# A change to a kernel

A Trainium2 kernel in Tile. Each change is traced through the code before it is run; then its result is given, and at the end why.

## The inputs

From the reference program:

~~~python
D_MODEL = 1024
BATCH = 1
SEQ = 256
DEPTH = 1
ATTN_HEADS = 8
HEAD_DIM = 64
ATTN_W = ATTN_HEADS * HEAD_DIM
MOBA_BLOCK = 256
MOBA_TOPK = 3
Q_CHUNK = 64
POOL_GROUPS = 4
POOL_GROUP_W = 128
POOL_W = POOL_GROUPS * POOL_GROUP_W
POOL_WINDOWS = (2, 4, 8, 16)
NUM_BUCKETS = 32
MAX_DISTANCE = 128
D_FF = 2816
CONV_W = 3
EPS = 1e-6
IN_W = 3 * ATTN_W + POOL_W + 2 * D_MODEL
DEPTH_2 = 2
N_MIXERS = 2
A_Q_HEADS = D_MODEL // HEAD_DIM
A_KV_HEADS = A_Q_HEADS // 4
A_GROUP = A_Q_HEADS // A_KV_HEADS
WINDOW = 128
B_HEADS = D_MODEL // HEAD_DIM
BLOCK = 128
REL_BUCKETS = 32
REL_MAX_DIST = 128
FORGET_BIAS_INIT = 2.0
N_A_LAYERS = (DEPTH_2 + 1) // 2
N_B_LAYERS = DEPTH_2 // 2
A_IN = (A_Q_HEADS + 2 * A_KV_HEADS) * HEAD_DIM
B_IN = 3 * B_HEADS * HEAD_DIM + B_HEADS
_drawn_inputs = setup_inputs
def setup_inputs(seed=0):
    out = dict(first_inputs(seed))
    for name, value in second_inputs(seed + 1).items():
        if name != "x":
            out[name + "_2"] = value
    return out
def setup_inputs(seed=0):
    import zlib
    import numpy as np
    out = dict(_drawn_inputs(seed))
    spreads = {}
    factors = {'ada_b': 3.575,
     'norm1_g': 8.0,
     'q_norm_g': 8.0,
     'k_norm_g': 8.0,
     'rel_bias': 8.0,
     'pool_scale': 8.0,
     'w_branch_attn': 6.409,
     'norm2_g': 8.0,
     'conv_b': 8.0,
     'norm_g_2': 7.436,
     'swa_q_g_2': 8.0,
     'swa_k_g_2': 8.0,
     'swa_sink_2': 64.0,
     'fox_b_f_2': 28.769,
     'fox_q_g_2': 8.0,
     'fox_k_g_2': 8.0}
    for name, (base, spread) in spreads.items():
        noise = np.random.default_rng([zlib.crc32(name.encode()), seed]).standard_normal(out[name].shape)
        drawn = base * np.exp(spread * noise) if base else spread * noise
        out[name] = __import__('jax').numpy.asarray(drawn.astype(out[name].dtype))
    for name, factor in factors.items():
        out[name] = (out[name] * factor).astype(out[name].dtype)
    return out
~~~

## The kernel

This version passes the check below. Parts that the changes do not touch are left out, as marked.

~~~python
from collections import deque
from contextlib import ExitStack
import numpy as np
import concourse.bass as bass
from concourse import mybir
F32 = mybir.dt.float32
F32R = mybir.dt.float32r
AF = mybir.ActivationFunctionType
ALU = mybir.AluOpType
AX = mybir.AxisListType
P = 128
S = 256
D = 1024
KT = 8
# ... lines 15 to 22 left out
_SM = [
    ("c", 8), ("c2", 8), ("adab", 48), ("adab2", 144), ("n1g", 8), ("n2g", 8), ("ng2", 48),
    ("qg", 1), ("kg", 1), ("sqg", 1), ("skg", 1), ("fqg", 1), ("fkg", 1), ("psc", 4),
    ("cw", 132), ("cb", 44), ("sink", 16), ("fb", 1), ("poolw", 512), ("rb", 8), ("rb2", 16),
]
_CS = [("ident", 128), ("flip", 128), ("tri", 256), ("mask", 256), ("inv", 64)]
_OH = 766
def _cols(spec):
    at, out = 0, {}
    for n, w in spec:
        out[n] = (at, at + w)
        at += w
    return out, at
SMC, NSM = _cols(_SM)
CSC, NCS = _cols(_CS)
class K:
    def __init__(self, ctx, tc, a, out):
# ... lines 40 to 50 left out
        self.ps = ep("ps", space=PS)
# ... lines 52 to 55 left out
        self.n_prep = 0
        self.n_unit = 0
        self.used = 0
        self.ready = deque()
        self.side = deque()
        self.pairs = deque()
        self.n_done = 0
# ... lines 63 to 68 stand in the diff
        self.mods = {}
    def add_w(self, src, cols, cuts):
        self.items.append(dict(kind="w", src=src, cols=cols, cuts=cuts))
    def add_ada(self, pair, k, mode):
        self.items.append(dict(kind="ada", src=self.a["ada1" if pair < 3 else "ada2"][pair if pair < 3 else pair - 3, k],
                               cols=2048, pair=pair, k=k, mode=mode))
    def pump(self):
        while self.n_dma < len(self.items) and (self.n_dma < RING or self.items[self.n_dma - RING].get("done")):
            it = self.items[self.n_dma]
            if self.n_dma in self.hooks:
                self.hooks.pop(self.n_dma)()
            t = self.wr.tile([P, 2048], F32, name=f"w{self.n_dma}", tag="w")
# ... lines 81 to 87 stand in the diff
        it = self.items[self.n_prep]
# ... lines 89 to 94 stand in the diff
            self.pump()
            return True
        if self.n_unit >= self.used + UNITS:
            return False
        j = it.setdefault("at", 0)
        lo_c, hi_c = it["cuts"][j], it["cuts"][j + 1]
        n = hi_c - lo_c
        hi = self.sp.tile([P, 1024], F32R, name=f"h{self.n_unit}", tag="uh")
# ... lines 103 to 127 stand in the diff
            self.credit -= 1
            self.side_step()
    def side_step(self):
        while self.side:
            try:
                next(self.side[0])
                return True
# ... lines 135 to 137 left out
    def aux_step(self):
        for g in list(self.aux):
            if next(g, self) is self:
                self.aux.remove(g)
    def flush_side(self):
        while self.aux or self.side:
            self.aux_step()
            self.side_step()
    def soon(self, g):
        if next(g, self) is not self:
            self.aux.append(g)
    def run_deferred(self, now=False):
        todo, self.deferred = self.deferred, []
        for it in todo:
            it[0] -= 1
            if it[0] < 0 or now:
                it[1]()
            else:
                self.deferred.append(it)
    def sm(self, name, j=0, w=1):
        lo = SMC[name][0] + j
        return self.smt[:, lo : lo + w]
    def cs(self, name, lo=0, hi=None):
        b, e = CSC[name]
        return self.cst[:, b + lo : e if hi is None else b + hi]
    def ptile(self, tag, bufs=1, cols=512, name=None):
        return self.ps.tile([P, cols], F32, name=name or tag, tag=tag, bufs=bufs)
    def mm(self):
        t = self.ps.tile([P, 2, 512], F32, name="mm", tag="mm", bufs=2)
        return t[:, :, :S], [t[:, 0, :S], t[:, 1, :S]]
    def mm_wide(self):
        t = self.ps.tile([P, 2, 512], F32, name="mm", tag="mm", bufs=2)
        return t, [t[:, 0, :W1], t[:, 1, :W1]]
    def wtile(self, shape, tag, bufs, dt=F32):
        return self.wk.tile(shape, dt, name=tag, tag=tag, bufs=bufs)
# ... lines 173 to 177 left out
        self.nc.vector.tensor_tensor(lo, src, hi.bitcast(F32), op=ALU.subtract)
    def ada(self, it):
        self.run_deferred(it["k"] == 0)
        nc, p, k = self.nc, it["pair"], it["k"]
        st = self.pair.setdefault(p, dict(acc=False, pe=None, part=False, n=0))
# ... lines 183 to 216 left out
    def ada_done(self, p):
        nc = self.nc
        st = self.pair[p]
# ... lines 220 to 231 left out
        bias = self.sm("adab", p * 16, 16) if p < 3 else self.sm("adab2", (p - 3) * 16, 16)
# ... lines 233 to 254 left out
    def square(self, n):
        nc = self.nc
        sq = self.wtile([P, S], "sq", 3)
# ... lines 258 to 271 left out
    def fresh(self, key):
# ... lines 273 to 276 left out
        self.hs = [(hh[:, n], hl[:, n]) for n in range(KT)]
        b = self.mods[key + ("b",)].unsqueeze(2).broadcast_to([P, KT, 2])
        nc.scalar.copy(hh[:, :, S:], b)
        nc.vector.tensor_tensor(hl[:, :, S:], b, hh[:, :, S:].bitcast(F32), op=ALU.subtract)
    def warm(self):
        self.nc.scalar.activation(self.junk, self.ones[:, :1], AF.Abs_reciprocal_sqrt)
    def rstd(self):
        nc = self.nc
        eps = 1024 * EPS
        ss = self.ptile("S", 2)[:, :S]
        nc.tensor.matmul(ss, self.ones, self.nacc, start=True, stop=True)
        y = self.wtile([P, S], "ny", 1)
        nc.scalar.activation(y, ss, AF.Abs_reciprocal_sqrt, bias=self.eps)
        t = self.wtile([P, S], "nu", 1)
# ... lines 291 to 294 left out
    def norm(self, y, lo=0, hi=KT):
        nc = self.nc
        a, b = self.mods[self.key + ("a",)], self.mods[self.key + ("b",)]
        ts = {}
        for n in range(lo, hi + 1):
            if n < hi:
                ts[n] = self.wtile([P, S], "nt", 3)
                nc.vector.scalar_tensor_tensor(ts[n], self.x[n], a[:, n : n + 1], y, op0=ALU.mult, op1=ALU.mult)
                nc.scalar.activation(self.hs[n][0][:, :S], ts[n], AF.Identity, bias=b[:, n : n + 1])
            if n > lo:
                m = n - 1
                nc.vector.scalar_tensor_tensor(self.hs[m][1][:, :S], ts[m], b[:, m : m + 1], self.hs[m][0][:, :S].bitcast(F32),
                                               op0=ALU.add, op1=ALU.subtract)
        self.h = [(u[:, :S], v[:, :S]) for u, v in self.hs]
    def first(self, i):
        self.run_deferred()
        wide, outs = self.mm_wide()
        if i == 0:
            self.prep(1)
        self.ws(outs, self.hs[:4], stop=False)
        hi, lo, n = self.unit()
# ... lines 316 to 321 stand in the diff
            self.quiet = False
        z = self.wtile([P, 2, S], "qn", 2)
        bw = self.wtile([P, 2], "bw", 2)
        self.nc.vector.tensor_copy(bw, wide[:, :, S])
        self.nc.vector.tensor_tensor(z, wide[:, :, :S], self.y.unsqueeze(1).broadcast_to([P, 2, S]), op=ALU.mult)
        return z, bw
    def ws(self, outs, xs, start=True, stop=True, wide=256, unit=None, base=0, used=1):
        hi, lo, n = unit or self.unit()
        rows = n // wide
        assert rows == len(xs)
        for r in range(rows):
            xh, xl = xs[r]
            for j, o in enumerate(outs):
                c = r * wide + base + j * P
                a, z = start and r == 0, stop and r == rows - 1
                self.nc.tensor.matmul(o, hi[:, c : c + P], xh, start=a, stop=False)
                self.nc.tensor.matmul(o, hi[:, c : c + P], xl, start=False, stop=False)
                self.nc.tensor.matmul(o, lo[:, c : c + P], xh, start=False, stop=z)
            if r == rows - 1:
                self.used += used
            self.tick(stop and r == rows - 1)
    def xs(self, outs, xs, start=True, stop=True):
        hi, lo, n = self.unit()
        rows = n // 256
        for r in range(rows):
            xh, xl = xs[r]
            wh, wl = hi[:, r * 256 : r * 256 + 256], lo[:, r * 256 : r * 256 + 256]
            for j, o in enumerate(outs):
                t = slice(j * P, j * P + P)
# ... lines 351 to 354 left out
            if r == rows - 1:
                self.used += 1
            self.tick(stop and r == rows - 1)
    def proj(self, how):
        self.run_deferred()
        both, outs = self.mm()
        how(outs, self.h[:4], stop=False)
        how(outs, self.h[4:], start=False)
        return both
    def ffn(self, gate, after, conv=False):
# ... lines 365 to 367 left out
        for i in range(FT):
            if i < 2:
                self.soon((self.conv_act if conv else self.act)(i, gh(i), *self.first(i)))
            else:
                self.soon((self.conv_act if conv else self.act)(i, gh(i), self.proj(self.ws)))
        for j in range(4):
            _, outs = self.mm()
            us = [4, 4, 4, 4, 3, 3]
            at = 0
            for n, u in enumerate(us):
                if n % 2 == 0:
                    self.run_deferred()
                xs = [gh(at + q) for q in range(u)]
                at += u
# ... lines 382 to 391 stand in the diff
            nc.scalar.activation(s, z[:, 0], AF.Silu, bias=bw[:, 0:1])
        yield
        if bw is None:
            nc.vector.tensor_tensor(s, s, z[:, 1], op=ALU.mult)
        else:
            nc.vector.scalar_tensor_tensor(s, z[:, 1], bw[:, 1:2], s, op0=ALU.add, op1=ALU.mult)
        yield
        nc.scalar.copy(dst[0], s)
        yield
        nc.vector.tensor_tensor(dst[1], s, dst[0].bitcast(F32), op=ALU.subtract)
    def conv_act(self, i, dst, z, bw=None):
        nc = self.nc
        if bw is not None:
            for j in range(2):
                nc.scalar.activation(z[:, j], z[:, j], AF.Identity, bias=bw[:, j : j + 1])
# ... lines 407 to 413 stand in the diff
        for j in range(2):
            w = self.sm("cw", 3 * (j * FT + i), 3)
            for d in (1, 2):
                nc.vector.scalar_tensor_tensor(ys[j][:, d:], z[:, j, : S - d], w[:, 2 - d : 3 - d], ys[j][:, d:],
                                               op0=ALU.mult, op1=ALU.add)
        yield
        yield
        yield
        s, v = ys
        nc.scalar.activation(s, s, AF.Silu)
        yield
        nc.vector.tensor_tensor(s, s, v, op=ALU.mult)
        yield
        nc.scalar.copy(dst[0], s)
        yield
        nc.vector.tensor_tensor(dst[1], s, dst[0].bitcast(F32), op=ALU.subtract)
    def resid(self, outs, j, gate):
        g = self.mods[gate]
        for i in range(2):
            n = 2 * j + i
            self.nc.vector.scalar_tensor_tensor(self.x[n], outs[i], g[:, n : n + 1], self.x[n], op0=ALU.mult, op1=ALU.add)
    def to_norm(self, key):
        def f(j):
            if j == 0:
                self.fresh(key)
            if j == 1:
                self.warm()
            for n in (2 * j, 2 * j + 1):
                self.square(n)
            for n in (2 * j, 2 * j + 1):
                self.factor(n)
# ... lines 445 to 448 left out
    def qk(self, both, dst, gains, then=None, by="ident"):
        nc = self.nc
        sq = self.wtile([P, 2, 256], "qn", 2)
        nc.scalar.activation(sq, both, AF.Square)
        yield
        r = self.wtile([P, 8], "r8", 2)
        nc.vector.tensor_reduce(r, sq.rearrange("p t (h d) -> p (t h) d", d=64), axis=AX.X, op=ALU.add)
        nc.vector.tensor_scalar(r, r, 64 * EPS, None, op0=ALU.add)
        nc.gpsimd.tensor_tensor(r, r, self.mhalf, op=ALU.pow)
        yield
        yield
        yield
        qn = self.wtile([P, 2, 256], "qn", 2)
        for t in range(2):
            nc.vector.tensor_tensor(qn[:, t].rearrange("p (h d) -> p h d", d=64), both[:, t].rearrange("p (h d) -> p h d", d=64),
                                    r[:, 4 * t : 4 * t + 4].unsqueeze(2).broadcast_to([P, 4, 64]), op=ALU.mult)
        yield
        yield
        yield
        yield
        ps = self.ptile("T")
        for j in range(2):
            for t in range(2):
                nc.tensor.transpose(ps[:, j * 256 + t * P : j * 256 + t * P + P], qn[:, t, j * P : j * P + P], self.cs(by))
        for d, g in zip(dst, gains):
            nc.scalar.activation(d, ps.rearrange("p (j s) -> p j s", j=2), AF.Identity, scale=g)
        if then is not None:
            then()
    def attend(self, pairs):
        self.pairs.extend(pairs)
# ... lines 479 to 504 stand in the diff
            self.side_step()
        while self.aux:
            self.aux_step()
    def scores(self, pr):
        nc = self.nc
        pr["s"] = []
        for i in range(2):
            ps = self.ptile("S", 2)
            nc.tensor.matmul(ps[:, 0:128], pr["qT"][:, 0:128], pr["kz"][i][:, 0:128], start=True, stop=True, skip_group_check=True)
            nc.tensor.matmul(ps[:, 128:384], pr["qT"][:, 128:256], pr["kz"][i], start=True, stop=True, skip_group_check=True)
# ... lines 515 to 527 stand in the diff
            pr["p"].append(p)
            if sink is not None:
                nc.vector.tensor_scalar(st[:, 2, i], st[:, 0, i], self.sm("sink", sink[i]), None, op0=ALU.add)
        for i, p in enumerate(pr["p"]):
            for j, c in enumerate((slice(0, 128), slice(128, 384))):
                nc.scalar.activation(p[:, c], p[:, c], AF.Exp, bias=st[:, 0, i, j : j + 1], scale=-1.0, accum_out=st[:, 1, i, j : j + 1])
        if sink is not None:
            nc.scalar.activation(st[:, 2], st[:, 2], AF.Exp)
    def scale(self, pr):
        nc = self.nc
        st = pr["st"]
        if pr.get("sink") is not None:
            nc.vector.tensor_tensor(st[:, 1], st[:, 1], st[:, 2], op=ALU.add)
        nc.vector.reciprocal(st[:, 1], st[:, 1])
        for i, p in enumerate(pr["p"]):
            nc.vector.tensor_scalar(p[:, 0:128], p[:, 0:128], st[:, 1, i, 0:1], None, op0=ALU.mult)
            nc.vector.tensor_scalar(p[:, 128:384], p[:, 128:384], st[:, 1, i, 1:2], None, op0=ALU.mult)
    def turn(self, pr, i):
        nc = self.nc
        p = pr["p"][i]
        ps = self.ptile("T")
        for j in range(3):
            nc.tensor.transpose(ps[:, j * P : j * P + P], p[:, j * P : j * P + P], self.cs(pr["by"]))
        pt = self.wtile([P, 384], "pt", 2)
        nc.scalar.copy(pt, ps[:, :384])
        pr.setdefault("pt", []).append(pt)
    def values(self, pr):
        nc = self.nc
        o = self.ptile("O")
        for i in range(2):
            nc.tensor.matmul(o[64 * i : 64 * i + 64, 0:256], pr["v"][i][:, 0], pr["pt"][i][:, 0:256],
                             start=True, stop=False, skip_group_check=True)
        for i in range(2):
            nc.tensor.matmul(o[64 * i : 64 * i + 64, 128:256], pr["v"][i][:, 1], pr["pt"][i][:, 256:384],
                             start=False, stop=True, skip_group_check=True)
        self.split(*pr["dst"], o[:, :S])
# ... lines 564 to 566 left out
        ps = self.ptile("T")
# ... lines 568 to 576 left out
    def setup(self):
# ... lines 578 to 598 left out
        for i in range(2):
            t = cp.tile([P, 8, 32], F32, name=f"crep{i}")
            nc.vector.tensor_copy(t, self.cact[:, 8 * i : 8 * i + 8].unsqueeze(2).broadcast_to([P, 8, 32]))
            self.crep.append(t)
        self.nsink = cp.tile([P, 16], F32, name="nsink")
        nc.vector.tensor_scalar(self.nsink, self.sm("sink", 0, 16), -1.0, None, op0=ALU.mult)
        self.kg = {}
        for n in ("kg", "skg", "fkg"):
            t = cp.tile([P, 2], F32, name=f"{n}2")
            nc.vector.memset(t, 0.0)
            for i in range(2):
                q = slice(64 * i, 64 * i + 64)
                nc.vector.tensor_scalar(t[q, i : i + 1], self.sm(n)[q], 8.0, None, op0=ALU.mult)
            self.kg[n] = t
# ... lines 613 to 617 left out
    def biases(self):
        self.scr1 = self.toeplitz(self.sm("rb", 0, 8), 33, self.oh[:, 0:383], "scr1")
        self.scr2 = self.toeplitz(self.sm("rb2", 0, 16), 33, self.oh[:, 383:766], "scr2")
    def block1_mixer(self, key, gate, after):
        nc = self.nc
        ar1 = self.ar.tile([P, 16, S], F32R, name="b1b", tag="ar1")
        at = [(ar1[:, 2 * i], ar1[:, 2 * i + 1]) for i in range(4)]
        pl = [(ar1[:, 8 + 2 * i], ar1[:, 9 + 2 * i]) for i in range(4)]
        ar2 = self.ar.tile([P, 16, S], F32, name="b1c", tag="ar2")
        for g in range(2):
            qT, v = ar2[:, 8 * g : 8 * g + 2], ar2[:, 8 * g + 6 : 8 * g + 8]
            kz = [ar2[:, 8 * g + 2 + 2 * s : 8 * g + 4 + 2 * s] for s in range(2)]
            self.rate = 0.5
            self.soon(self.qk(self.proj(self.xs), [qT], [self.sm("qg")], by="flip"))
            self.soon(self.qk(self.proj(self.xs), kz, [self.kg["kg"][:, s : s + 1] for s in range(2)]))
            if g == 0:
                self.biases()
                ar0 = self.ar.tile([P, 16, S], F32, name="b1a", tag="ar0")
                sga, sgp, bt = ar0[:, 0:8], ar0[:, 8:16], ar0[:, 8:16]
                self.load_bias(bt, self.scr1, 8)
            self.tokens(v)
            pairs = []
            for j in range(2):
                hs = [4 * g + 2 * j + s for s in range(2)]
# ... lines 642 to 651 stand in the diff
            outs = self.proj(self.ws)
            self.soon(self.pool(outs, i, ext, pl))
        self.rate = 1.0
        for i in range(4):
            outs = self.proj(self.ws)
            if i == 0:
                self.flush_side()
            nc.scalar.activation(sga[:, 2 * i : 2 * i + 2], outs, AF.Sigmoid)
        for i in range(4):
            outs = self.proj(self.ws)
            nc.scalar.activation(sgp[:, 2 * i : 2 * i + 2], outs, AF.Sigmoid)
        self.flush_side()
        mt = self.ar.tile([P, 2, 8, S], F32R, name="b1m", tag="ar2")
        m = [(mt[:, 0, i], mt[:, 1, i]) for i in range(8)]
        for ch in range(2):
            for src, gt in ((at, sga), (pl, sgp)):
                for np_ in range(2):
                    self.run_deferred()
                    both, outs = self.mm()
                    self.ws(outs, src)
                    n = slice(ch * 4 + np_ * 2, ch * 4 + np_ * 2 + 2)
                    nc.vector.tensor_tensor(gt[:, n], both, gt[:, n], op=ALU.mult)
                    if gt is sgp:
                        nc.vector.tensor_tensor(sga[:, n], sga[:, n], sgp[:, n], op=ALU.add)
                        self.split(mt[:, 0, n], mt[:, 1, n], sga[:, n])
        self.mix_out(m, gate, after, 0)
    def pool(self, outs, i, ext, pl):
        nc = self.nc
        for j in range(2):
            g = 2 * i + j
            w = POOL_WINDOWS[g]
            pt = self.wtile([P, S], "nt", 3)
            nc.scalar.copy(pt, outs[:, j])
            nc.scalar.copy(ext[0][:, 16:], outs[:, j])
            cur, d = 0, 1
            while d < w:
                nc.vector.tensor_tensor(ext[1 - cur][:, 16:], ext[cur][:, 16:], ext[cur][:, 16 - d : 16 - d + S], op=ALU.add)
                cur, d = 1 - cur, 2 * d
            e = ext[cur]
            z = self.wtile([P, S], "ny", 1)
            nc.vector.scalar_tensor_tensor(z, e[:, 16:], 1.0 / w, pt, op0=ALU.mult, op1=ALU.subtract)
            f = self.wtile([P, 16], "f16", 2)
            nc.vector.tensor_tensor(f, e[:, 16:32], self.cs("inv", 16 * g, 16 * g + 16), op=ALU.mult)
            nc.vector.tensor_tensor(z[:, :16], f, pt[:, :16], op=ALU.subtract)
            yield
            yield
            yield
            ps = self.ptile("T")
            nc.tensor.matmul(ps[:, :S], self.sm("poolw", 128 * g, 128), z, start=True, stop=True)
            t = self.wtile([P, S], "nu", 1)
            nc.scalar.activation(t, ps[:, :S], AF.Identity, scale=self.sm("psc", g))
            self.split(*pl[g], t)
            yield
    def tokens(self, v):
        self.nc.scalar.copy(v, self.proj(self.xs))
    def turned(self, i, then):
        nc = self.nc
        z, bw = self.first(i)
        def rest():
            for j in range(2):
                nc.scalar.activation(z[:, j], z[:, j], AF.Identity, bias=bw[:, j : j + 1])
            yield
            yield
            ps = self.ptile("T").rearrange("p (t c) -> p t c", t=2)
            for j in range(2):
                for t in range(2):
                    nc.tensor.transpose(ps[:, t, j * P : j * P + P], z[:, j, t * P : t * P + P], self.cs("ident"))
            yield from then(ps)
        self.soon(rest())
    def keep(self, v):
        def f(ps):
            self.nc.scalar.copy(v, ps)
            yield
# ... lines 725 to 755 stand in the diff
        ar1 = self.ar.tile([P, 16, S], F32R, name="swaa", tag="ar1")
        at = [(ar1[:, 2 * i], ar1[:, 2 * i + 1]) for i in range(8)]
        ar2 = self.ar.tile([P, 16, S], F32, name="swac", tag="ar2")
# ... lines 759 to 768 stand in the diff
                kv = [2 * (i // 2) + s for s in range(2)]
# ... lines 770 to 779 stand in the diff
        x = self.wtile([P, S], "ny", 1)[:16]
        nc.scalar.activation(x, o[:16], AF.Identity, bias=self.sm("fb")[:16])
        e = self.wtile([P, S], "nu", 1)[:16]
        nc.vector.scalar_tensor_tensor(e, x, -1.0, x, op0=ALU.mult, op1=ALU.max)
        nc.scalar.activation(e, e, AF.Exp, scale=-1.0)
        nc.scalar.activation(e, e, AF.Ln, bias=self.ones[:16, :1])
        yield
        nc.vector.scalar_tensor_tensor(x, x, 0.0, e, op0=ALU.min, op1=ALU.subtract)
        yield
        ps = self.ptile("T")
        for t in range(2):
            nc.tensor.transpose(ps[:, 16 * t : 16 * t + 16], x[:, t * P : t * P + P], self.cs("ident", 0, 16)[:16])
        lf = self.wtile([P, 2, 16], "lf", 1)
        nc.vector.tensor_copy(lf, ps[:, :32].rearrange("p (t h) -> p t h", t=2))
        yield
        tri = self.cs("tri")
        ps = self.ptile("T")
        nc.tensor.matmul(ps[:16, :S], lf[:, 0], tri, start=True, stop=False, skip_group_check=True)
        nc.tensor.matmul(ps[:16, P:S], lf[:, 1], tri[:, :P], start=False, stop=True, skip_group_check=True)
        nf = self.wtile([P, S], "nt", 3)[:16]
        nc.vector.tensor_scalar(nf, ps[:16, :S], -1.0, None, op0=ALU.mult)
        scr = self.dr.tile([16, S], F32, name="scrf")
        nc.gpsimd.dma_start(scr, nf)
        s = scr[:]
        nc.gpsimd.dma_start(fb, bass.AP(tensor=s.tensor, offset=s.offset, ap=[[0, P], [S, 16], [1, S]]))
        yield
        ps = self.ptile("T")
        nc.tensor.matmul(ps[:, 0:16], tri[:, :P], lf[:, 0], start=True, stop=True, skip_group_check=True)
# ... lines 808 to 816 stand in the diff
        return d[:, 0:128], d[:, 128:384]
    def fox_mixer(self, gate, after):
        fb = self.ar.tile([P, 16, S], F32, name="foxb", tag="ar0")
        ar1 = self.ar.tile([P, 16, S], F32R, name="foxa", tag="ar1")
        at = [(ar1[:, 2 * i], ar1[:, 2 * i + 1]) for i in range(8)]
        ar2 = self.ar.tile([P, 16, S], F32, name="foxc", tag="ar2")
        fq = self.wtile([P, 2, 16], "fq", 1)
        self.rate, self.n_done = 0.5, 0
        for g in range(4):
            b = 8 * (g % 2)
            qT, v = ar2[:, b : b + 2], ar2[:, b + 6 : b + 8]
            kz = [ar2[:, b + 2 + 2 * s : b + 4 + 2 * s] for s in range(2)]
            pairs = []
            for j in range(2):
                hs = [4 * g + 2 * j + s for s in range(2)]
# ... lines 832 to 851 stand in the diff
    def up(t):
        return [(t[i], 2048, FULL) for i in range(FT)]
    def down(t):
        return [(t[j, :, lo * 256 : hi * 256], (hi - lo) * 256, [0, (hi - lo) * 128, (hi - lo) * 256])
                for j in range(4) for lo, hi in ((0, 8), (8, 16), (16, 22))]
# ... lines 857 to 869 stand in the diff
        (up(a["w13"][2]) + down(a["w2"][2]), [(6, 4, 20, "ve"), (9, 22, 32, "ve")]),
        (fox[:2] + [(a["fox_f"], 1024, [0, 1024])] + fox[2:] + out(a["fox_out"]), []),
        (up(a["w13"][3]) + down(a["w2"][3]), []),
    ]
    todo = deque((p, q) for p in range(1, 12) for q in range(8))
    for q in range(8):
        k.add_ada(0, q, "pe")
    for ws, parts in phases:
        at = {}
        for n, lo, hi, mode in parts:
            for r in range(n):
                at.setdefault(lo + int(r * (hi - lo) / n), []).append(mode)
        for c, w in enumerate(ws):
            for mode in at.get(c, []):
                k.add_ada(*todo.popleft(), mode)
            k.add_w(*w)
    assert not todo
    its = k.items
    for i, it in enumerate(its):
        if it["kind"] == "ada":
            nx = its[i + 1] if i + 1 < len(its) else {}
            it["last"] = not (nx.get("kind") == "ada" and nx["mode"] == it["mode"] and nx["pair"] == it["pair"])
def body(tc, a, out, stop=99):
    with ExitStack() as ctx:
        k = K(ctx, tc, a, out)
        stream(k, a)
# ... lines 896 to 898 left out
        N1, N2 = ("one", 0), ("one", 1)
        k.prep_one()
# ... lines 901 to 904 left out
        for _ in range(7):
            k.prep_one()
        k.prep(4)
        k.fresh(N1)
        k.norm(y)
# ... lines 910 to 932 left out
def _bucket(dist):
    n = np.maximum(dist, 0)
    nf = np.maximum(n, 1).astype(np.float32)
    large = 16 + (np.log(nf / np.float32(16)) / np.float32(np.log(8.0)) * np.float32(16)).astype(np.int32)
    return np.where(n < 16, n, np.minimum(large, 31))
def _lay(i):
    f = lambda n: np.asarray(i[n])
    vec = lambda v: v.reshape(-1, P).T
    rep = lambda v: np.tile(v.reshape(-1), 2).reshape(P, 1)
    def cols(w):
        r, n = w.shape
        return np.ascontiguousarray(w.reshape(r // P, P, n // 256, 256).transpose(2, 1, 0, 3)).reshape(n // 256, P, r * 2)
# ... lines 945 to 952 stand in the diff
        return np.ascontiguousarray(w.reshape(4, P, 2, 2, 256).transpose(2, 1, 3, 0, 4)).reshape(2, P, 2048)
    def ada(w):
        v = w.shape[1] // D
        return w.reshape(8, P, v // 2, 2, 8, 4, 32).transpose(2, 0, 1, 5, 3, 4, 6)
    a = {}
    a["x"] = np.ascontiguousarray(f("x")[0].T.reshape(KT, P, S).transpose(1, 0, 2))
    a["ada1"] = np.ascontiguousarray(ada(f("ada_w")[0])).reshape(3, 8, P, 2048)
    w = f("ada_w_2")
    a["ada2"] = np.ascontiguousarray(ada(np.concatenate([w[0], w[1]], axis=1))).reshape(9, 8, P, 2048)
    w = f("w_in")[0]
    order = [w[:, 512 * s + 256 * g : 512 * s + 256 * g + 256] for g in range(2) for s in range(3)]
    a["w_in"] = cols(np.concatenate(order + [w[:, 1536:]], axis=1))
    a["wba"], a["wbp"] = branch(f("w_branch_attn")[0]), branch(f("w_branch_pool")[0])
    a["w_out"] = out(f("w_out")[0])
    a["w_up"], a["w_down"] = up(f("w_up")[0]), cols(f("w_down")[0])
    w = f("ffn_w13_2")
    a["w13"] = np.stack([up(w[l, j]) for l in range(2) for j in range(2)])
    w = f("ffn_w2_2")
    a["w2"] = np.stack([cols(w[l, j]) for l in range(2) for j in range(2)])
# ... lines 972 to 984 stand in the diff
        lo, hi = SMC[n]
        sm[: v.shape[0], lo:hi] = v
    put("c", vec(f("c")[0]))
    put("c2", vec(f("c_2")[0]))
    put("adab", vec(f("ada_b")[0]))
    put("adab2", vec(f("ada_b_2").reshape(-1)))
# ... lines 991 to 993 left out
    for n, s in (("qg", "q_norm_g"), ("kg", "k_norm_g"), ("sqg", "swa_q_g_2"), ("skg", "swa_k_g_2"), ("fqg", "fox_q_g_2"), ("fkg", "fox_k_g_2")):
# ... lines 995 to 998 left out
    put("sink", np.broadcast_to(f("swa_sink_2")[0], (P, 16)))
    put("fb", f("fox_b_f_2")[0].reshape(16, 1))
    put("poolw", f("pool_w")[0].transpose(1, 0, 2).reshape(P, 512))
    for n, s in (("rb", "rel_bias"), ("rb2", "rel_bias_2")):
        put(n, np.concatenate([f(s), np.ones((1, f(s).shape[1]), np.float32)]))
    a["small"] = sm
    cs = np.zeros((P, NCS), np.float32)
    t = np.arange(S)
    dist = np.arange(P)[:, None] + P - t[None, :]
    inv = np.concatenate([1.0 / np.minimum(np.arange(16) + 1, w) for w in POOL_WINDOWS])
    for n, v in (("ident", np.eye(P)), ("flip", np.eye(P)[::-1]), ("tri", np.arange(P)[:, None] <= t[None, :]), ("mask", np.where(dist >= 0, 0.0, NEG)),
                 ("inv", np.broadcast_to(inv, (P, 64)))):
        lo, hi = CSC[n]
        cs[:, lo:hi] = v
    a["consts"] = cs
    dist = 255 - np.arange(383)
    oh = np.zeros((33, 2, 383), np.float32)
    for m, ok in enumerate((dist >= 0, (dist >= 0) & (dist < P))):
        oh[:32, m] = (np.arange(32)[:, None] == _bucket(dist)[None, :]) & ok[None, :]
        oh[32, m] = np.where(ok, 0.0, NEG)
# ... lines 1019 to 1032 left out
~~~

## The check

Each version is built for the chip and then run in the instruction-level simulator with its race detector on. The run must end, and the outputs must be finite and agree with the reference within bounds. A version can fail by a data race, a semaphore race, a deadlock, NaN or inf, wrong values, a read of memory that it has not written, or a refusal by the build. The simulator fills memory that was never written with NaN and refuses most reads of bytes that still belong to an earlier tile. Tile gives a tile its slot at its first write; tiles of one tag take their slots in the order in which the code first writes them, while other ready work may be reordered; a deadlock over slots is found when the kernel is built.

## Change 1, to the kernel above

~~~diff
--- before.py
+++ after.py
@@ -63,6 +63,7 @@
         self.aux = []
         self.deferred = []
         self.credit = 0.0
+        self.lows = []
         self.quiet = False
         self.rate = 1.0
         self.pair = {}
@@ -81,7 +82,7 @@
             self.nc.sync.dma_start(t[:, : it["cols"]], it["src"])
             it["tile"] = t
             self.n_dma += 1
-    def prep_one(self):
+    def prep_one(self, force=False):
         if self.n_prep >= len(self.items):
             return False
         self.pump()
@@ -89,6 +90,8 @@
         if "tile" not in it:
             return False
         if it["kind"] == "ada":
+            if it["k"] == 0 and self.deferred and not force:
+                return False
             self.ada(it)
             it["done"] = True
             self.n_prep += 1
@@ -103,25 +106,34 @@
         lo = self.sp.tile([P, 1024], F32R, name=f"l{self.n_unit}", tag="ul")
         src = it["tile"][:, lo_c:hi_c]
         self.nc.scalar.copy(hi[:, :n], src)
-        self.nc.vector.tensor_tensor(lo[:, :n], src, hi[:, :n].bitcast(F32), op=ALU.subtract)
+        self.lows.append((lo[:, :n], src, hi[:, :n], it if j + 2 == len(it["cuts"]) else {}))
         self.ready.append((hi, lo, n))
         self.n_unit += 1
         it["at"] = j + 1
         if j + 2 == len(it["cuts"]):
-            it["done"] = True
             self.n_prep += 1
         self.pump()
         return True
+    def low_halves(self):
+        todo, self.lows = self.lows, []
+        for lo, src, hi, it in todo:
+            self.nc.vector.tensor_tensor(lo, src, hi.bitcast(F32), op=ALU.subtract)
+            it["done"] = True
     def prep(self, n=1):
+        self.low_halves()
         while n and self.prep_one():
+            self.low_halves()
             n -= 1
     def unit(self):
         while not self.ready:
-            assert self.prep_one(), "the stream stands still"
+            assert self.prep_one(True), "the stream stands still"
+        if len(self.lows) >= len(self.ready):
+            self.low_halves()
         return self.ready.popleft()
     def tick(self, last=False):
         self.aux_step()
         if not (last or self.quiet):
+            self.low_halves()
             self.prep_one()
         self.credit = self.credit + self.rate if self.side else 0.0
         while self.credit >= 1:
@@ -316,6 +328,7 @@
         self.ws(outs, self.hs[4:6], start=False, stop=False, unit=(hi[:, :512], lo[:, :512], 512), used=0)
         if i == 0:
             self.y = self.rstd()
+            self.prep(1)
         self.ws(outs, self.hs[6:], start=False, unit=(hi[:, 512:], lo[:, 512:], 512))
         if i == 1:
             self.norm(self.y)
@@ -382,10 +395,13 @@
                 if n < 5:
                     self.ws(outs, xs, start=n == 0, stop=False)
                 else:
-                    self.finish(outs, xs, j, gate, after)
+                    self.quiet = j == 3
+                    self.ws(outs, xs, start=False)
+                    self.resid(outs, j, gate)
+                    after(j)
     def act(self, i, dst, z, bw=None):
         nc = self.nc
-        s = self.wtile([P, 384], "p", 4)[:, :S]
+        s = self.wtile([P, 384], "p", 6)[:, :S]
         if bw is None:
             nc.scalar.activation(s, z[:, 0], AF.Silu)
         else:
@@ -407,7 +423,7 @@
         ys = []
         for j in range(2):
             u = j * FT + i
-            y = self.wtile([P, 384], "p", 4)[:, :S]
+            y = self.wtile([P, 384], "p", 6)[:, :S]
             nc.scalar.activation(y, z[:, j], AF.Identity, bias=self.sm("cb", u), scale=self.sm("cw", 3 * u + 2))
             ys.append(y)
         yield
@@ -479,26 +495,28 @@
         if not self.side:
             self.side.append(self.heads())
     def heads(self):
-        prev = None
-        while self.pairs or prev:
+        one = two = None
+        while self.pairs or one or two:
             pr = self.pairs.popleft() if self.pairs else None
             if pr is not None:
                 self.scores(pr)
-            if prev is not None:
-                self.scale(prev)
-            yield
+            if one is not None:
+                self.scale(one)
+            if pr is not None or one is not None:
+                yield
             if pr is not None:
                 self.soften(pr)
-            if prev is not None:
-                self.turn(prev, 0)
-            yield
-            if prev is not None:
-                self.turn(prev, 1)
+            if two is not None:
+                self.turn(two, 0)
+            if pr is not None or two is not None:
                 yield
-                self.values(prev)
+            if two is not None:
+                self.turn(two, 1)
+                yield
+                self.values(two)
                 self.n_done += 1
                 yield
-            prev = pr
+            one, two = pr, one
     def need(self, n):
         while self.n_done < n:
             self.aux_step()
@@ -515,13 +533,13 @@
             pr["s"].append(ps)
     def soften(self, pr):
         nc = self.nc
-        st = self.wtile([P, 3, 2, 2], "st", 3)
+        st = self.wtile([P, 3, 2, 2], "st", 4)
         pr["st"], pr["p"] = st, []
         sink = pr.get("sink")
         for i in range(2):
             ps = pr["s"][i]
-            b0, b1 = pr["bias"][i]()
-            p = self.wtile([P, 384], "p", 4)
+            p = self.wtile([P, 384], "p", 6)
+            b0, b1 = pr["bias"][i](p)
             init = 3e38 if sink is None else self.nsink[:, sink[i] : sink[i] + 1]
             nc.vector.tensor_tensor_reduce(p[:, 0:128], ps[:, 0:128], b0, -1.0, init, ALU.add, ALU.min, st[:, 0, i, 0:1])
             nc.vector.tensor_tensor_reduce(p[:, 128:384], ps[:, 128:384], b1, -1.0, init, ALU.add, ALU.min, st[:, 0, i, 1:2])
@@ -642,10 +660,10 @@
                 pairs.append(dict(
                     qT=qT[:, j], kz=[kz[s][:, j] for s in range(2)],
                     v=[v[:, :, (2 * j + s) * 64 : (2 * j + s) * 64 + 64] for s in range(2)],
-                    bias=[lambda h=h: (bt[:, h, 128:256], bt[:, h, 0:256]) for h in hs],
+                    bias=[lambda p, h=h: (bt[:, h, 128:256], bt[:, h, 0:256]) for h in hs],
                     dst=at[2 * g + j], by="flip"))
             self.attend(pairs)
-        ext = [self.wtile([P, 384], "d", 2)[:, : 16 + S] for i in range(2)]
+        ext = [self.wtile([P, 16 + S], "sq", 3) for i in range(2)]
         for e in ext:
             nc.vector.memset(e[:, :16], 0.0)
         for i in range(2):
@@ -725,31 +743,27 @@
         return f
     def mix_out(self, at, gate, after, late=8):
         self.rate = 1.0
-        self.run_deferred()
-        outs = []
-        for i in range(2):
-            outs.append(self.mm()[1])
+        outs = {}
+        for j in (2, 3, 0, 1):
+            self.run_deferred()
+            outs[j] = self.mm()[1]
             self.need(min(late, 3))
-            self.ws(outs[i], at[0:3], stop=False)
+            self.ws(outs[j], at[0:3], stop=False)
             self.need(min(late, 6))
-            self.ws(outs[i], at[3:6], start=False, stop=False)
+            self.ws(outs[j], at[3:6], start=False, stop=j > 1)
+            if j > 1:
+                self.resid(outs[j], j, gate)
         self.flush_side()
-        hi, lo, n = self.unit()
-        for i in range(2):
-            c = slice(512 * i, 512 * i + 512)
-            self.ws(outs[i], at[6:], start=False, unit=(hi[:, c], lo[:, c], 512), used=i)
-            self.resid(outs[i], i, gate)
-            after(i)
-        for j in (2, 3):
-            self.run_deferred()
-            _, o = self.mm()
-            self.ws(o, at[:4], stop=False)
-            self.finish(o, at[4:], j, gate, after)
-    def finish(self, outs, xs, j, gate, after):
-        self.quiet = j == 3
-        self.ws(outs, xs, start=False)
-        self.resid(outs, j, gate)
-        after(j)
+        for j in range(4):
+            if j % 2 == 0:
+                hi, lo, n = self.unit()
+            if j > 1:
+                outs[j] = self.mm()[1]
+            c = slice(512 * (j % 2), 512 * (j % 2) + 512)
+            self.quiet = j == 3
+            self.ws(outs[j], at[6:], start=j > 1, unit=(hi[:, c], lo[:, c], 512), used=j % 2)
+            self.resid(outs[j], j, gate)
+            after(j)
     def swa_mixer(self, gate, after):
         bt = self.ar.tile([P, 16, S], F32, name="swab", tag="ar0")
         self.load_bias(bt, self.scr2, 16)
@@ -759,10 +773,9 @@
         kz = [ar2[:, 2 * s : 2 * s + 2] for s in range(2)]
         v = ar2[:, 4:6]
         self.rate, self.n_done = 1.15, 0
-        self.turned(0, self.keep(v))
-        self.turned(1, lambda ps: self.qk(ps, kz, [self.kg["skg"][:, s : s + 1] for s in range(2)]))
+        self.turned(0, lambda ps: self.qk(ps, kz, [self.kg["skg"][:, s : s + 1] for s in range(2)]))
         for i in range(4):
-            qT = ar2[:, 6 + 2 * (i % 2) : 8 + 2 * (i % 2)]
+            qT = ar2[:, 6 + 2 * (i % 3) : 8 + 2 * (i % 3)]
             pairs = []
             for j in range(2):
                 hs = [8 * (i // 2) + 4 * s + 2 * (i % 2) + j for s in range(2)]
@@ -770,10 +783,14 @@
                 pairs.append(dict(
                     qT=qT[:, j], kz=[kz[s][:, i // 2] for s in range(2)],
                     v=[v[:, :, u * 64 : u * 64 + 64] for u in kv],
-                    bias=[lambda h=h: (bt[:, h, 128:256], bt[:, h, 0:256]) for h in hs],
+                    bias=[lambda p, h=h: (bt[:, h, 128:256], bt[:, h, 0:256]) for h in hs],
                     sink=hs, dst=at[2 * i + j], by="flip"))
-            self.soon(self.qk(self.proj(self.xs), [qT], [self.sm("sqg")], by="flip",
-                              then=lambda pairs=pairs: self.attend(pairs)))
+            norm = lambda ps, qT=qT, pairs=pairs: self.qk(ps, [qT], [self.sm("sqg")], by="flip", then=lambda: self.attend(pairs))
+            if i == 0:
+                self.turned(1, norm)
+                self.tokens(v)
+            else:
+                self.soon(norm(self.proj(self.xs)))
         self.mix_out(at, gate, after)
     def fox_gates(self, o, fb, fq):
         nc = self.nc
@@ -808,9 +825,8 @@
         nc.tensor.matmul(ps[:, 16:32], self.ones, lf[:, 0], start=True, stop=False, skip_group_check=True)
         nc.tensor.matmul(ps[:, 16:32], tri[:, :P], lf[:, 1], start=False, stop=True, skip_group_check=True)
         nc.vector.tensor_copy(fq, ps[:, :32].rearrange("p (t h) -> p t h", t=2))
-    def fox_bias(self, h, fb, fq):
-        nc = self.nc
-        d = self.wtile([P, 384], "d", 2)
+    def fox_bias(self, d, h, fb, fq):
+        nc = self.nc
         mask = self.cs("mask")
         nc.vector.scalar_tensor_tensor(d[:, 0:128], fb[:, h, 0:128], fq[:, 0, h : h + 1], mask[:, 128:256], op0=ALU.add, op1=ALU.add)
         nc.vector.scalar_tensor_tensor(d[:, 128:384], fb[:, h], fq[:, 1, h : h + 1], mask, op0=ALU.add, op1=ALU.add)
@@ -832,20 +848,22 @@
                 pairs.append(dict(
                     qT=qT[:, j], kz=[kz[s][:, j] for s in range(2)],
                     v=[v[:, :, (2 * j + s) * 64 : (2 * j + s) * 64 + 64] for s in range(2)],
-                    bias=[lambda h=h: self.fox_bias(h, fb, fq) for h in hs],
+                    bias=[lambda p, h=h: self.fox_bias(p, h, fb, fq) for h in hs],
                     dst=at[2 * g + j], by="ident"))
+            norms = [lambda ps, qT=qT: self.qk(ps, [qT], [self.sm("fqg")]),
+                     lambda ps, kz=kz, pairs=pairs: self.qk(ps, kz, [self.kg["fkg"][:, s : s + 1] for s in range(2)],
+                                                            then=lambda: self.attend(pairs))]
             if g == 0:
-                self.turned(0, self.keep(v))
-                self.turned(1, lambda ps: self.qk(ps, [qT], [self.sm("fqg")]))
+                for i in range(2):
+                    self.turned(i, norms[i])
                 self.run_deferred()
                 o = self.mm()[1][0]
                 self.ws([o], self.h, wide=P)
                 self.soon(self.fox_gates(o, fb, fq))
             else:
-                self.tokens(v)
-                self.soon(self.qk(self.proj(self.xs), [qT], [self.sm("fqg")]))
-            self.soon(self.qk(self.proj(self.xs), kz, [self.kg["fkg"][:, s : s + 1] for s in range(2)],
-                              then=lambda pairs=pairs: self.attend(pairs)))
+                for f in norms:
+                    self.soon(f(self.proj(self.xs)))
+            self.tokens(v)
         self.mix_out(at, gate, after)
 FULL = [0, 1024, 2048]
 def stream(k, a):
@@ -857,13 +875,12 @@
     def whole(t, n):
         return [(t[i], 2048, FULL) for i in range(n)]
     def out(t):
-        first = [(t[0][:, c : c + 1536], 1536, [0, 768, 1536]) for c in (0, 1536)] + [(t[0][:, 3072:], 1024, [0, 1024])]
-        return first + [(t[1][:, c : c + 2048], 2048, FULL) for c in (0, 2048)]
+        return [(t[:, c : c + 1536], 1536, [0, 768, 1536]) for c in range(0, 6144, 1536)] + [(t[:, 6144:], 2048, FULL)]
     br = [(a[n][c], 2048, FULL) for c in range(2) for n in ("wba", "wbp")]
     fox = whole(a["fox_in"], 12)
     phases = [
         (whole(a["w_in"], 16) + br + out(a["w_out"]), [(16, 6, 22, "ve")]),
-        (up(a["w_up"]) + down(a["w_down"]), [(8, 3, 19, "pe"), (9, 22, 32, "ve")]),
+        (up(a["w_up"]) + down(a["w_down"]), [(8, 3, 19, "pe"), (9, 24, 33, "ve")]),
         (up(a["w13"][0]) + down(a["w2"][0]), [(8, 4, 20, "ve"), (9, 22, 32, "ve")]),
         (whole(a["swa_in"], 6) + out(a["swa_out"]), [(6, 3, 9, "pe")]),
         (up(a["w13"][1]) + down(a["w2"][1]), [(8, 4, 20, "ve"), (9, 22, 32, "ve")]),
@@ -945,8 +962,7 @@
     def out(w):
         a = w.reshape(8, P, 4, 256)
         c = lambda j, lo, hi: a[lo:hi, :, j].transpose(1, 0, 2).reshape(P, -1)
-        first = [c(0, 0, 6), c(1, 0, 6), c(0, 6, 8), c(1, 6, 8)]
-        return np.stack([np.concatenate(first, 1), np.concatenate([c(2, 0, 8), c(3, 0, 8)], 1)])
+        return np.concatenate([c(j, 0, 6) for j in (2, 3, 0, 1)] + [c(j, 6, 8) for j in range(4)], axis=1)
     def up(w):
         return np.ascontiguousarray(w.reshape(8, P, 2, FT, P).transpose(3, 1, 0, 2, 4)).reshape(FT, P, 2048)
     def branch(w):
@@ -972,13 +988,13 @@
     heads = [8 * (q // 2) + 4 * s + 2 * (q % 2) + j for q in range(4) for j in range(2) for s in range(2)]
     w = f("swa_w_in_2")[0]
     q = w[:, :D].reshape(D, 16, 64)[:, heads].reshape(D, D)
-    a["swa_in"] = cols(np.concatenate([w[:, D + 256 :], w[:, D : D + 256], q], axis=1))
+    a["swa_in"] = cols(np.concatenate([w[:, D : D + 256], q[:, :256], w[:, D + 256 :], q[:, 256:]], axis=1))
     a["swa_out"] = out(f("swa_w_out_2")[0].reshape(16, 64, D)[heads].reshape(D, D))
     w = f("fox_w_in_2")[0]
     a["fox_f"] = np.zeros((P, 8, P), np.float32)
     a["fox_f"][:, :, :16] = w[:, 3 * D :].reshape(8, P, 16).transpose(1, 0, 2)
     a["fox_f"] = a["fox_f"].reshape(P, 1024)
-    a["fox_in"] = cols(np.concatenate([w[:, D * s + 256 * g : D * s + 256 * g + 256] for g in range(4) for s in (2, 0, 1)], axis=1))
+    a["fox_in"] = cols(np.concatenate([w[:, D * s + 256 * g : D * s + 256 * g + 256] for g in range(4) for s in range(3)], axis=1))
     a["fox_out"] = out(f("fox_w_out_2")[0])
     sm = np.zeros((P, NSM), np.float32)
     def put(n, v):
~~~

### Trace

1. Hunks, in order.
 - `self.lows` is added. `prep_one` takes `force` and holds back an ada item with k==0 while `deferred` is non-empty.
 - The `lo` subtraction and `done` move into `low_halves`; `prep`, `unit` and `tick` call it.
 - `first(0)` gains a `prep(1)`.
 - `finish` is inlined in `ffn`.
 - Tag "p" goes from 4 to 6, "st" from 3 to 4; "d" disappears from the printed lines. `ext` moves to "sq".
 - `heads` becomes three pairs deep, and bias lambdas take `p`.
 - `mix_out` is reordered to 2,3,0,1 with a partial `resid`.
 - swa and fox projection orders change, and swa uses three qT slots.
 - The host layouts of `out`, `swa_in` and `fox_in` change, and one ada part moves.

2. Can a unit be consumed before its `lo` is written? Units enter `ready` and `lows` together, so `lows` is the newest part of `ready`. With ready=3 and lows=1 the front unit is already flushed. With ready=1 and lows=1, `len(self.lows) >= len(self.ready)` flushes before `popleft`. This line covers quiet stretches too, where `tick` does not flush.

3. Can the late `done` stall the stream? `pump` needs item n_dma-RING done. The assert in `unit` runs only when `ready` is empty, and by step 2 `lows` is empty then, so every earlier item is done and `pump` at the head of `prep_one` can issue. A k==0 ada item at the head is admitted by `prep_one(True)`. The weight tile is read by the subtraction before `done` lets its slot be reused.

4. `out` layout: `c(j,0,6)` is 6*256=1536 columns; four make 6144, and four of 512 make 2048. The stream cuts 1536 into 768+768, so each `ws` sees 3 rows of 256 against `at[0:3]` and `at[3:6]`. The last item gives 1024+1024; slices of 512 are 2 rows against `at[6:]`. Orders 2,3,0,1 and 0..3 agree on both sides. There are still five items, so ada positions in that phase hold. How the DRAM tensor's shape is declared is left out.

5. `mix_out` in PSUM: "mm" has 2 slots of two banks. j=2: allocate, close (`stop=j > 1`), `resid`, release; j=3 likewise. j=0 and j=1 stay open, filling both. In the last loop j=0 closes and is read by `resid` before `outs[2] = self.mm()[1]`, so a slot is free. The second group for j=2 has `start=j > 1`, and each output has its own bank. The open groups for 0 and 1 continue with start False. x[4..7] receive two additions; `after(0)` and `after(1)` square only x[0..3].

6. Is `mods[gate]` there for the earlier `resid`? Pairs 1 and 2 fall in phase 0 at indices 6..21. If modulations run shift, scale, gate, the mixer gate is in pair 1, finished at index 13, before output item 20. The swa gate (chunk 5 of 18) is in pair 5, finished in phase 2; fox's chunk 14 is in pair 10, finished in phase 5. The part counts 16+17+17+6+17+15 make 88, so the assert holds. The moved part gives indices 24..32 of 34 items. The unpacking of pairs is in lines left out.

7. `heads` by hand: step 1 scores p0; 2 soften p0; 3 scores p1 and scale p0; 4 soften p1; 5 scores p2 and scale p1; 6 soften p2 and turn p0; 7 turn p0; 8 values p0. Live "p" tiles at step 6 are p0, p1, p2 times two, which is 6, equal to the bufs. p3 is softened only after step 7. "st" needs 3. "S" holds one pair, softened before the next scores. With no new pair, step 5 scales p1, and later p1 passes as `two`; no pair is lost and no empty iteration spins.

8. Fox, group 0. `first(1)` gives the q generator 8 ticks, reaching its 9th next. The gate projection gives 8 more, so q finishes there at tick 2 and k reaches its 9th next. In `tokens`, k finishes at tick 2 and attends. Gates: first next at `soon`, tick 1, tick 2 (`lf`), tick 3 (fb DMA), tick 4 (`fq`). At rate 0.5, scores come at tick 3 and soften at tick 5. Is fq read too early? No: tick 4 writes it, and fb is written at tick 3. v is copied after tick 8; values p0 is step 8, about tick 17.

9. Fox reuse of `ar2` by g%2. From that tick count group 0 ends its values near tick 23. Group 1 attends at 32; group 2's q writes b=0 at 48 and its v at 56. Group 1's values end near 55; group 3 writes q at 72 and v at 80. Group 2 attends at 56 and ends near 79. Group 3's attend lands in the eighth tick of its `tokens`, where at most scores can be emitted before the v copy. No old reader is emitted after a new write.

10. Swa: the q generator started by `turned(1)` needs ten more nexts. `tokens(v)` gives eight and then copies v; attend follows two ticks later. Slots `6 + 2 * (i % 3)` end at 12 of 16. i=3 rewrites slot 0 after tick 32, while the i=0 scores are out by about 14. The host order k, q0, v, q1.. matches the code, and fox's q, k, v with `fox_f` after two items does too.

11. "T" has one slot, and `qk` keeps it as `both` over yields. The k generator of swa takes T at its 3rd next and reads it last at its 7th, inside `first(1)`. At tick 2 of the next projection it takes T again and finishes; the second generator comes later in `aux` and takes T after it. Side work, which also uses T, has not begun. In fox the second generator holds T during the gate projection, again before any attend. "qn": at the end of `first(1)` qn0 and z1 are live, exactly 2; tick 2 frees qn0, then z1, before the new square.

12. Fox bias in `p`: `tensor_tensor_reduce` reads b0 and writes the same `p[:, 0:128]`, element on element; it takes one PSUM and one SBUF tensor, within the Trainium skill's limit of one PSUM tensor input on VectorE. `p[:, 128:384]` is filled before its own reduce.

13. `ext` holds two of three "sq" slots until the pools end; `square` comes later, after `flush_side`. Width 272 is needed for 16+S. Space: "p" +3072 bytes, "d" -3072, "sq" +192, "st" +64, about 256 more per partition; the total cannot be formed. Block 1's sgp overlaps bt, but `flush_side` precedes those writes.

14. Late binding: `norms`, `norm` and the bias lambdas bind qT, kz, pairs and h by default arguments.

15. Weighing: no fault follows from the printed lines. The riskiest access is the fox soften's read of `fq` one tick after its write. Hidden ada lines and the space total leave some doubt. The forecast is a pass.

Verdict before the run: it passes the check (chance of passing: 80 in 100).

### Result

The version passed the check.

## Why change 1 passed

A near version read memory that it had not written, or went out of bounds:

~~~text
RuntimeError: Attempt to read data for sbuf tensor l0_222 (id: 52) accessed memory that's uninitialized
~~~

From that version to this one:

~~~diff
--- before.py
+++ after.py
@@ -121,10 +121,12 @@
             it["done"] = True
     def prep(self, n=1):
+        self.low_halves()
         while n and self.prep_one():
+            self.low_halves()
             n -= 1
     def unit(self):
         while not self.ready:
             assert self.prep_one(True), "the stream stands still"
-        if len(self.ready) == 1:
+        if len(self.lows) >= len(self.ready):
             self.low_halves()
         return self.ready.popleft()
~~~

The place most easily broken is the `lo` half. `prep_one` no longer writes it but leaves it in `self.lows`, while `self.ready` already offers the unit to `ws` and `xs`. Every prepared unit joins both lists, and `low_halves` empties `self.lows` whole, so the pending units are the newest of `ready`. The front unit is unwritten exactly when `len(self.lows) >= len(self.ready)`. `unit` tests that and flushes before `popleft`. The added `low_halves` calls in `prep` are a second guard.

In `unit`, the near version flushed only at `len(self.ready) == 1`, and its `prep` never did; only `tick` flushed besides. The eight leading ada items make no unit, so `prep(4)` leaves up to four units in both lists (`UNITS` is not printed). The first `unit()` then pops unit 0 with more than one ready and nothing is flushed. The first matmul on `lo` comes before the first `tick`. The message names `l0_222` as uninitialized, and `name=f"l{self.n_unit}"` makes that unit 0's low half. It does not name the reading instruction; that it is this matmul is likely.

The deciding rule, that a version can fail by a read of memory that it has not written, comes from the message and the check.

On a chip. No chip run of this version is shown, and a pass in the simulator leaves that open.

The trace in hindsight. The forecast was right, and step 2 decided it: it closed the risk with the very line that the near version lacked. One side number is false. Step 7 says ""st" needs 3", but `scale(one)`, the last reader of `st`, comes before the next `soften` takes one, so 1 is live at a time; the 4 slots suffice either way. The counts 88, 6 live "p" tiles and 256 bytes hold on recount. Steps 4, 6 and 13 left doubts on unprinted lines: the declared DRAM shape, the pair unpacking and the space total. The pass settles these for the check. It does not separately test the tick counts of steps 8 to 11.

To carry over. When the write of a buffer is deferred while its handle is already queued for readers, compare the number of pending writes with the queue length at each pop. Run the first pop after a multi-item prefill by hand.
